# A change to a kernel

A Trainium2 kernel in Tile. Each change is traced through the code before it is run; then its result is given, and at the end why.

## The inputs

From the reference program:

~~~python
D_MODEL = 1024
BATCH = 1
SEQ = 256
DEPTH = 1
N_META = 16
BLOCK = 128
PAD_FRONT = BLOCK - N_META
HEAD_DIM = 64
FOX_HEADS = 8
SWA_Q_HEADS = 8
SWA_KV_HEADS = 2
WINDOW = 128
N_BUCKETS = 32
MAX_DISTANCE = 128
D_FF = 2816
EPS = 1e-6
NEG = -1e30
FORGET_BIAS_INIT = 2.0
FOX_W = FOX_HEADS * HEAD_DIM
SWA_QW = SWA_Q_HEADS * HEAD_DIM
SWA_KVW = SWA_KV_HEADS * HEAD_DIM
D_IN = 3 * FOX_W + FOX_HEADS + SWA_QW + 2 * SWA_KVW + 2 * D_MODEL
DEPTH_2 = 2
N_MIXERS = 2
N_A = (DEPTH_2 + 1) // 2
N_B = DEPTH_2 // 2
CHUNK = 128
A_WIDTH = D_MODEL
A_GROUPS = 8
A_GROUP_DIM = A_WIDTH // A_GROUPS
N_HEADS = 8
HEAD_DIM_2 = D_MODEL // N_HEADS // 2
V_HEAD_DIM = 2 * HEAD_DIM_2
QK_WIDTH = N_HEADS * 2 * HEAD_DIM_2
V_WIDTH = N_HEADS * V_HEAD_DIM
Q_BLOCK = 128
ROT_DIM = HEAD_DIM_2 // 4
ROPE_THETA = 500000.0
D_FF_2 = 4 * D_MODEL
PLE_DIM = 256
MAX_POS_OFFSET = 4096
RMS_EPS = 1e-6
LN_EPS = 1e-5
SUBLN_EPS = 1e-5
_drawn_inputs = setup_inputs
def setup_inputs(seed=0):
    out = dict(first_inputs(seed))
    for name, value in second_inputs(seed + 1).items():
        if name != "x":
            out[name + "_2"] = value
    return out
def setup_inputs(seed=0):
    import zlib
    import numpy as np
    out = dict(_drawn_inputs(seed))
    spreads = {}
    factors = {'forget_bias': 28.88,
     'fox_q_norm': 3.124,
     'fox_k_norm': 3.106,
     'swa_q_norm': 5.824,
     'swa_k_norm': 6.53,
     'swa_sinks': 8.0,
     'g_ple_pre_2': 4.957,
     'a_ln_g_2': 3.549,
     'a_ln_b_2': 7.77,
     'b_lam_q1_2': 8.0,
     'b_lam_k1_2': 4.471,
     'b_lam_q2_2': 8.0,
     'b_subln_g_2': 2.701,
     'ple_b_gate_2': 25.636}
    for name, (base, spread) in spreads.items():
        noise = np.random.default_rng([zlib.crc32(name.encode()), seed]).standard_normal(out[name].shape)
        drawn = base * np.exp(spread * noise) if base else spread * noise
        out[name] = __import__('jax').numpy.asarray(drawn.astype(out[name].dtype))
    for name, factor in factors.items():
        out[name] = (out[name] * factor).astype(out[name].dtype)
    return out
~~~

## The kernel

This version passes the check below. Parts that the changes do not touch are left out, as marked.

~~~python
import math
from collections import deque
from contextlib import ExitStack
import numpy as np
import concourse.bass as bass
import concourse.tile as tile
from concourse import mybir
from concourse._compat import with_exitstack
F32 = mybir.dt.float32
F32R = mybir.dt.float32r
I32 = mybir.dt.int32
ACT = mybir.ActivationFunctionType
ALU = mybir.AluOpType
PSUM = bass.MemoryType.PSUM
D = 1024
KD = 8
T = 272
M0 = 16
S = 256
# ... lines 20 to 26 stand in the diff
OH0 = 271
OH1 = 383
OHL = OH0 + OH1
TOK3 = [(0, 128), (128, 128), (256, 16)]
TOK2 = [(0, 128), (128, 128)]
PC = {}
def _pcols():
    n = 0
    for name in ["ffn1_norm", "mix_norm", "ffn2_norm"]:
        PC[name] = n
        n += 8
    for name in ["g_mix_pre", "g_mix_post", "g_ffn_pre", "g_ffn_post", "g_ple_pre", "g_ple_post", "ple_b_gate"]:
        for i in range(2):
            PC[name, i] = n
            n += 8
    for name in ["fox_q_norm", "fox_k_norm", "swa_q_norm", "swa_k_norm", "forget_bias", "subln_g"]:
        PC[name] = n
        n += 1
    for name, w in [("swa_sinks", 8), ("lam_q", 2), ("lam_k", 2), ("w_fa", 64)]:
# ... lines 46 to 49 left out
CC = {"ident": 0, "ones": 128, "bones": 256, "mask": 258, "tril": 530, "invf": 658, "sgn": 659, "end": 660}
# ... lines 51 to 82 left out
def kernel_body(ctx, tc, hT_in, w_in_all, par_in, cst_in, oh_in, tab_in, pT_in, pos_in,
                           ln_in, wsT_in, out, plan, upto=99):
    nc = tc.nc
    PEe, V, A, G = nc.tensor, nc.vector, nc.scalar, nc.gpsimd
    perm = ctx.enter_context(tc.tile_pool(name="perm", bufs=1))
    wst_p = ctx.enter_context(tc.tile_pool(name="wst", bufs=1))
    whl_p = ctx.enter_context(tc.tile_pool(name="whl", bufs=1))
    big = ctx.enter_context(tc.tile_pool(name="big", bufs=1))
    tmp = ctx.enter_context(tc.tile_pool(name="tmp", bufs=2))
    ps_p = ctx.enter_context(tc.tile_pool(name="ps", bufs=1, space=PSUM))
# ... lines 93 to 108 left out
    def prep_hi(u, n=1, dst=None):
        if u < n_units:
            h = dst if dst is not None else whl_p.tile([128, 1024], F32R, name="wh", tag="wh", bufs=LOOK + 3)
            for c in parts(n):
                A.activation(out=h[:, c], in_=stage[u][:, c], func=ACT.Copy)
            whi[u] = h
    def prep_lo(u, n=1, dst=None):
        if u < n_units:
            l = dst if dst is not None else whl_p.tile([128, 1024], F32R, name="wl", tag="wl", bufs=LOOK + 2)
# ... lines 118 to 122 left out
    def ahead(tag=None):
        hi, lo = None, None
        if tag:
            st["look"] += 1
            t = big.tile([128, 2, 1024], F32R, name="wx", tag=tag)
# ... lines 128 to 131 left out
    def ahead_at(extra, n):
        if isinstance(extra.get(n), int):
            st["look"] = extra[n]
        elif n in extra:
            ahead(extra[n])
    def need(u):
        while st["u"] <= u + st["look"]:
            ahead()
    side = []
    def start(gen):
        s = [0, gen, False]
        side.append(s)
        return s
    def step(s):
        try:
            s[0] = next(s[1])
            if s[0] is None:
                s[0] = 1
        except StopIteration:
            s[2] = True
            side.remove(s)
    def pump():
        for s in list(side):
# ... lines 155 to 157 left out
    def drain(s=None):
        if s is None:
            while side:
                for x in list(side):
                    if not x[2]:
                        step(x)
        else:
            while not s[2]:
                step(s)
    def block(name, k, m, n=1):
        pump()
        b = st["b"]
        st["b"] += n
        for i in range(n):
            plan.append((name, k, m + i))
        u, o = divmod(b, 8)
        need(u)
        return whi[u][:, o * 128:(o + n) * 128], wlo[u][:, o * 128:(o + n) * 128]
    def mm3(ps, wh, wl, xh, xl, first, last):
        PEe.matmul(ps, lhsT=wh, rhs=xh, start=first, stop=False)
        PEe.matmul(ps, lhsT=wh, rhs=xl, start=False, stop=False)
        PEe.matmul(ps, lhsT=wl, rhs=xh, start=False, stop=last)
    def mmps():
# ... lines 181 to 187 stand in the diff
            stages = [evac(m, ps[i][:, 0:ncol]) or [] for i, m in enumerate(g)]
            for j in range(max(len(x) for x in stages) - keep):
                for x in stages:
                    if j < len(x) - keep:
                        x[j]()
            for f in held:
                f()
            held[:] = [x[j] for j in range(-keep, 0) for x in stages if x]
# ... lines 196 to 202 stand in the diff
                if i >= 4 or (n == 0 and i < lead) or (len(g) == 1 and spare):
                    spare -= len(g) == 1
                    ps.append(aux("o"))
                else:
                    ps.append(mmps())
            for k in range(K):
                xh, xl = rhs(k)
                ws = []
                for i, m in enumerate(g):
                    ahead_at(extra, nb)
                    nb += 1
                    wh, wl = block(name, k, m)
                    if len(g) == 1 or k >= TUNE['first']:
                        mm3(ps[i][:, 0:ncol], wh, wl, xh, xl, k == 0, k == K - 1)
                    else:
                        ws.append(wh)
                        PEe.matmul(ps[i][:, 0:ncol], lhsT=wh, rhs=xh, start=k == 0, stop=False)
                        PEe.matmul(ps[i][:, 0:ncol], lhsT=wl, rhs=xh, start=False, stop=False)
                for i, wh in enumerate(ws):
                    PEe.matmul(ps[i][:, 0:ncol], lhsT=wh, rhs=xl, start=False, stop=k == K - 1)
            out.append((g, ps))
            if n or not late:
                for o in out:
                    take(*o)
                out = []
        for f in held:
            f()
    def slot(i, shape, dt, name):
        return big.tile(shape, dt, name=name, tag=f"slot{i}")
    def tt(shape, name, dt=F32, bufs=2):
        return tmp.tile(shape, dt, name=name, tag=name, bufs=bufs)
    def ta(shape, name):
        return tmp.tile(shape, F32, name=name, tag="ring", bufs=6)
    cst = perm.tile([128, CC["end"]], F32, name="cst")
    par = perm.tile([128, PC["end"]], F32, name="par")
    hT = perm.tile([128, KD, T], F32, name="hT")
    xt = {}
    def C(name, n, p=128):
        return cst[0:p, CC[name]:CC[name] + n]
    def P(name, j=0, n=1, p=128):
        return par[0:p, PC[name] + j:PC[name] + j + n]
# ... lines 244 to 255 left out
    ident = C("ident", 128)
    ones = C("ones", 128)
    nhalf = perm.tile([128, 32], F32, name="nhalf")
    G.memset(nhalf, -0.5)
    scrap = perm.tile([128, 1], F32, name="scrap")
    def split_x(src, gcol, hi, lo):
        A.activation(out=hi, in_=src, func=ACT.Copy, scale=gcol)
        V.scalar_tensor_tensor(out=lo, in0=src, scalar=gcol, in1=hi.bitcast(F32), op0=ALU.mult, op1=ALU.subtract)
    def split_hi(src, hi):
        A.activation(out=hi, in_=src, func=ACT.Copy)
    def split_lo(src, hi, lo):
        V.tensor_tensor(out=lo, in0=src, in1=hi.bitcast(F32), op=ALU.subtract)
    def split(src, hi, lo):
        split_hi(src, hi)
        split_lo(src, hi, lo)
    def split_xh(src, gcol, hi):
        A.activation(out=hi, in_=src, func=ACT.Copy, scale=gcol)
    def split_xl(src, gcol, hi, lo):
        V.scalar_tensor_tensor(out=lo, in0=src, scalar=gcol, in1=hi.bitcast(F32), op0=ALU.mult, op1=ALU.subtract)
    def touch(func):
        A.activation(out=scrap, in_=nhalf[:, 0:1], func=func, scale=-1.0)
    class Sq:
        def __init__(self, ncol, sep=1):
            self.n, self.ncol, self.s, self.sep, self.rest = 0, ncol, [], sep, None
        def square(self, src, s=None):
            s = s if s is not None else tt([128, self.ncol], "acc" if self.n == 0 else "sq", bufs=2 if self.n == 0 else 4)
            A.activation(out=s, in_=src, func=ACT.Square)
            if self.n == 0:
                self.acc = s
            self.s.append(s)
            self.n += 1
        def accum(self, i):
            if 0 < i < KD - self.sep:
                V.tensor_tensor(out=self.acc, in0=self.acc, in1=self.s[i], op=ALU.add)
        def later(self, first, step):
            yield first
            for i in range(1, KD - self.sep):
                self.accum(i)
                yield step
        def add(self, src):
            self.square(src)
            self.accum(self.n - 1)
    res = {}
    def norm_gen(sq, ncol, eps, waits, copy=True, only_eps=False):
        toks = TOK3 if ncol == T else TOK2
# ... lines 301 to 304 left out
        if sq.rest:
            drain(sq.rest)
        st = [sa[:, 0:1], sa[:, 1:2] if one else sb[:, 0:1], sb[:, 1:2]]
        def stat(b, src, first, last):
            c0, n = toks[b]
            PEe.matmul(st[b][0:n], lhsT=src[:, c0:c0 + n], rhs=ones[:, 0:1], start=first, stop=last)
# ... lines 311 to 333 left out
        G.tensor_tensor(out=r[:, 0:2], in0=r[:, 0:2], in1=nhalf[:, 0:2], op=ALU.pow)
# ... lines 335 to 340 left out
        for b, (c0, n) in enumerate(toks):
            PEe.matmul(rp[:, c0:c0 + n], lhsT=r[0:n, b:b + 1].to_broadcast([n, 128]), rhs=ident[0:n, 0:n], start=True, stop=True)
        res["Rp"] = rp
        if copy:
            R = tt([128, T], "R")
# ... lines 346 to 350 left out
    def xr(c0, ncol):
        h, l = xt["h"], xt["l"]
        return lambda k: (h[:, k, c0:c0 + ncol], l[:, k, c0:c0 + ncol])
    def resid(c0, gnext, sq):
        def f(m, ps):
# ... lines 356 to 358 left out
            def act():
                split_xh(h, g, hi)
                sq.square(h)
            def vec():
                split_xl(h, g, hi, lo)
                sq.accum(m)
            return [act, vec]
        return f
    def finish(c0=M0):
# ... lines 368 to 372 left out
    sq = Sq(T, 0)
# ... lines 374 to 399 left out
    def swiglu(tag, ncol, sq, gnext, after):
        c0 = T - ncol
        rg = start(norm_gen(sq, ncol, EPS, WAITS[tag]))
        per = 7 if ncol == T else 8
        ah = [slot(i, [128, per, ncol], F32R, "ah") for i in range((FF + per - 1) // per)]
        al = [slot(4 + i, [128, per, ncol], F32R, "al") for i in range((FF + per - 1) // per)]
        pend = {}
        def evac(m, ps):
            drain(rg)
            R = res["R"][:, 0:ncol]
            t = ta([128, T], "t")[:, 0:ncol]
            V.tensor_tensor(out=t, in0=ps, in1=R, op=ALU.mult)
            if m < FF:
                pend[m] = t
                return [lambda: A.activation(out=t, in_=t, func=ACT.Silu), lambda: None]
            j = m - FF
            hi, lo = ah[j // per][:, j % per], al[j // per][:, j % per]
            def product():
                V.tensor_tensor(out=t, in0=t, in1=pend.pop(j), op=ALU.mult)
            return [lambda: None, product, lambda: split_hi(t, hi), lambda: split_lo(t, hi, lo)]
        touch(ACT.Silu)
        gemm(tag + "_w_in", [[0, FF, 1, FF + 1]] + [[m] for j in range(2, FF) for m in (j, FF + j)],
             KD, xr(c0, ncol), ncol, evac, 2)
        after()
        new_x()
        sq2 = Sq(ncol, 0)
        gemm(tag + "_w_out", [[m] for m in range(KD)], FF,
             lambda k: (ah[k // per][:, k % per], al[k // per][:, k % per]), ncol, resid(c0, gnext, sq2))
# ... lines 428 to 430 left out
    def bias_vectors():
        oh = big.tile([33, OHL], F32, name="oh", tag="f")
        tab = tmp.tile([33, 8], F32, name="tab", tag="tab", bufs=1)
        G.memset(tab[32:33, :], NEG)
        G.dma_start(out=oh, in_=oh_in)
        G.dma_start(out=tab[0:32, :], in_=tab_in)
        lq = tt([64, 2], "lq", bufs=1)
        V.tensor_tensor(out=lq, in0=P("lam_q", 0, 2, 64), in1=P("lam_k", 0, 2, 64), op=ALU.mult)
        yield 24
        e = big.tile([8, OHL], F32, name="eb", tag="ep")
        for c0, n in ((0, OH0), (OH0, OH1)):
            ps = aux("t")
            PEe.matmul(ps[0:8, 0:n], lhsT=tab, rhs=oh[:, c0:c0 + n], start=True, stop=True)
            A.activation(out=e[:, c0:c0 + n], in_=ps[0:8, 0:n], func=ACT.Copy)
            yield 3
        G.dma_start(out=ebd, in_=e)
        G.dma_start(out=ebr, in_=bass.AP(ebd.tensor, ebd.offset, [[0, 128], [1, 8 * OHL]]))
        ps = aux("t")
        PEe.matmul(ps[:, 0:2], lhsT=ones[0:64, :], rhs=lq, start=True, stop=True)
        yield 3
        le = tt([128, 2], "le", bufs=1)
        A.activation(out=le, in_=ps[:, 0:2], func=ACT.Exp)
        yield 8
        lam = perm.tile([128, 2], F32, name="lam")
        V.tensor_tensor(out=lam[:, 0:1], in0=le[:, 1:2], in1=le[:, 0:1], op=ALU.subtract)
        V.tensor_scalar(out=lam[:, 0:1], in0=lam[:, 0:1], scalar1=LAMBDA_INIT, scalar2=None, op0=ALU.subtract)
        V.tensor_scalar(out=lam[:, 1:2], in0=P("subln_g"), scalar1=1.0 - LAMBDA_INIT, scalar2=None, op0=ALU.mult)
        rot["nlam"], rot["g"] = lam[:, 0:1], lam[:, 1:2]
    rot = {}
# ... lines 460 to 476 stand in the diff
        xs = xr(M0, S)
        s0 = big.tile([128, 1744], F32, name="s0", tag="slot0")
# ... lines 479 to 558 stand in the diff
            yield TUNE['fg'][0]
            A.activation(out=e, in_=e, func=ACT.Exp)
            yield TUNE['fg'][1]
            V.tensor_scalar(out=e, in0=e, scalar1=1.0, scalar2=None, op0=ALU.add)
            A.activation(out=e, in_=e, func=ACT.Ln)
            yield TUNE['fg'][2]
            V.scalar_tensor_tensor(out=e, in0=z, scalar=0.0, in1=e, op0=ALU.min, op1=ALU.subtract)
            c = ta([8, T], "fc")
# ... lines 567 to 581 stand in the diff
            for b, (t0, n) in enumerate(TOK3):
                PEe.transpose(pv[0:n, 128 * b:128 * b + 128], raw[:, t0:t0 + n], ident)
            A.activation(out=dst[:, 0:2, c0:c0 + 128], in_=pv[:, 0:256].rearrange("p (b c) -> p b c", b=2), func=ACT.Copy)
            A.activation(out=dst[0:16, 2, c0:c0 + 128], in_=pv[0:16, 256:384], func=ACT.Copy)
        def evac_v(dst):
            def f(m, ps):
                raw = big.tile([128, T], F32, name="raw", tag="sin" if m % 2 else "cos")
                evac_R(ps, raw)
# ... lines 590 to 603 stand in the diff
            heads.append((h, r, qn[r, h // 2], kn[r, h // 2], vn[:, :, 64 * h:64 * h + 64], None, of, h // 2, h % 2))
        for t in range(4):
            for j in range(2):
                r = slice(64 * j, 64 * j + 64)
                heads.append((t + 4 * j, r, qbn[r, t], kbn[r, :], vbn[:, :, 64 * j:64 * j + 64],
                              sb[j][:, t], osw, t, j))
        hs = {}
        def at_a(i):
# ... lines 612 to 628 stand in the diff
            w = 0 if bias is None else 1
            if w:
                for c0 in (144, 417):
                    G.tensor_copy(out=n[:, c0:c0 + 1], in_=nsink[:, h:h + 1])
            for b, (o0, s0_, l) in enumerate(((0, 0, 144), (145, 144, 272))):
                V.tensor_tensor_reduce(out=n[:, o0:o0 + l], in0=sc[:, s0_:s0_ + l], in1=fb[:, s0_:s0_ + l], scale=-1.0,
                                       scalar=nsink[:, h:h + 1] if w else 3e38, op0=ALU.add, op1=ALU.min,
                                       accum_out=mx[:, b:b + 1])
                A.activation(out=p[:, o0:o0 + l + w], in_=n[:, o0:o0 + l + w], func=ACT.Exp, scale=-1.0,
                             bias=mx[:, b:b + 1], accum_out=mx[:, 2 + b:3 + b])
            hs[i] = (p, mx)
        def at_b(i):
            p, mx = hs[i]
            V.reciprocal(out=mx[:, 4:6], in_=mx[:, 2:4])
            for b, (o0, l) in enumerate(((0, 144), (145, 272))):
                V.tensor_scalar(out=p[:, o0:o0 + l], in0=p[:, o0:o0 + l], scalar1=mx[:, 4 + b:5 + b], scalar2=None,
                                op0=ALU.mult)
            hs[i] = p
        def at_c(i):
            j = heads[i][8]
            p = hs[i]
            if j == 0:
                hs["o"] = aux("o")
            po = hs["o"]
            pt = aux("t")
            PEe.transpose(pt[:, 0:128], p[:, 0:128], ident)
            PEe.transpose(pt[:, 128:256], p[:, 145:273], ident)
            PEe.transpose(pt[:, 256:384], p[:, 273:401], ident)
            PEe.transpose(po[0:16, 256:384], p[:, 128:144], ident)
            PEe.transpose(po[0:16, 384:512], p[:, 401:417], ident)
            t = big.tile([128, 384], F32, name="pt", tag="pt" if i % 2 else "praw")
            tc_ = tt([16, 256], "ptc")
            A.activation(out=t, in_=pt[:, 0:384], func=ACT.Copy)
            A.activation(out=tc_, in_=po[0:16, 256:512], func=ACT.Copy)
            hs[i] = (t, tc_, po)
        def at_e(i):
            h, r, q, k, v, bias, o, t, j = heads[i]
            pt, pc, po = hs.pop(i)
            o0, o1 = po[r, 0:128], po[r, 128:256]
            PEe.matmul(o0, lhsT=v[:, 0], rhs=pt[:, 0:128], start=True, stop=False)
            PEe.matmul(o0, lhsT=v[0:16, 1], rhs=pc[:, 0:128], start=False, stop=True)
            PEe.matmul(o1, lhsT=v[:, 0], rhs=pt[:, 128:256], start=True, stop=False)
            PEe.matmul(o1, lhsT=v[:, 1], rhs=pt[:, 256:384], start=False, stop=False)
            PEe.matmul(o1, lhsT=v[0:16, 2], rhs=pc[:, 128:256], start=False, stop=True)
            if j:
                split(po[:, 0:256], o[:, 0, t], o[:, 1, t])
        def attn_gen():
            w = TUNE['at']
            at_a(0)
# ... lines 678 to 685 stand in the diff
                at_c(i)
                yield w[2]
                if i < 15:
                    at_b(i + 1)
                at_e(i)
                yield w[3]
        ag = start(attn_gen())
        def evac_gate(g):
            def f(m, ps):
                t = tt([128, T], "t")[:, 0:S]
                evac_R(ps, t)
                A.activation(out=gate[g][:, m], in_=t, func=ACT.Tanh, scale=0.5)
            return f
        gemm("wga", [[m] for m in range(KD)], KD, xs, S, evac_gate(0))
        gemm("wgb", [[m] for m in range(KD)], KD, xs, S, evac_gate(1))
        yh = slot(0, [128, KD, S], F32R, "yh")
        yl = slot(1, [128, KD, S], F32R, "yl")
        yf = slot(2, [128, KD, S], F32, "yf")
        srcs, held = (of, osw), []
        lead = TUNE['lead']
        order = [(0, m) for m in range(lead)]
        for m in range(KD):
            order += [(1, m)] + ([(0, m + lead)] if m + lead < KD else [])
        for i, (j, m) in enumerate(order):
            if i == lead:
                drain()
            ps = mmps()[:, 0:S]
            for k in range(4):
                wh, wl = block(("wbf", "wbs")[j], k, m)
                mm3(ps, wh, wl, srcs[j][:, 0, k], srcs[j][:, 1, k], k == 0, k == 3)
            if j == 0:
                V.scalar_tensor_tensor(out=yf[:, m], in0=gate[0][:, m], scalar=1.0, in1=ps, op0=ALU.add, op1=ALU.mult)
                continue
            t = ta([128, T], "t")[:, 0:S]
            V.scalar_tensor_tensor(out=t, in0=gate[1][:, m], scalar=1.0, in1=ps, op0=ALU.add, op1=ALU.mult)
            V.tensor_tensor(out=t, in0=t, in1=yf[:, m], op=ALU.add)
            split_hi(t, yh[:, m])
            if held:
                split_lo(*held.pop())
            held.append((t, yh[:, m], yl[:, m]))
        split_lo(*held.pop())
        new_x()
        sq2 = Sq(S, 0)
        gemm("w_out", [[0, 1, 2, 3], [4], [5], [6], [7]], KD, lambda k: (yh[:, k], yl[:, k]), S, resid(M0, gnext, sq2), lead=2)
        return sq2
    sq = mixer(sq, "ffn2_norm")
    if upto == 2:
        return finish()
    late = {}
    def late_loads():
        w = big.tile([128, 2, KD, 128], F32, name="wsb", tag="slot3")
        g = slot(7, [128, 2, D], F32, "lnb")
        G.dma_start(out=w[:, 0], in_=wsT_in.rearrange("p (g t) -> p g t", g=KD))
        G.dma_start(out=w[:, 1], in_=bass.AP(ln_in.tensor, ln_in.offset + 2 * D, [[0, 128], [128, KD], [1, 128]]))
        G.dma_start(out=g, in_=bass.AP(ln_in.tensor, ln_in.offset, [[0, 128], [D, 2], [1, D]]))
        V.tensor_tensor(out=w[:, 0], in0=w[:, 0], in1=C("tril", 128).unsqueeze(1).to_broadcast([128, KD, 128]), op=ALU.mult)
        pi = big.tile([128, S], I32, name="posi", tag="sin")
        G.dma_start(out=pi, in_=bass.AP(pos_in.tensor, pos_in.offset, [[0, 128], [1, S]]))
        late["pos"] = pi
        late["ws"], late["bs"], late["ln"] = w[:, 0], w[:, 1], g
    sq = swiglu("ffn2", S, sq, ("g_mix_pre", 0), late_loads)
    if upto == 3:
        return finish()
# ... lines 749 to 758 stand in the diff
        def finish(self, gnext, filler=None, catch=(), func=None):
            if func:
                touch(func)
            rg = start(norm_gen(self.sq, S, self.eps, (1, 2, 3) if filler else (0, 0, 0), False))
            if filler:
                filler()
            drain(rg)
            R = res["Rp"][:, 0:S]
            if not gnext:
                for m in range(0, KD, 2):
                    t = slot(m // 2, [128, 2, S], F32, "t2")
                    h = hs_[:, m:m + 2]
                    for j in range(m, m + 2):
                        A.activation(out=self.f[:, j], in_=self.f[:, j], func=ACT.Copy, scale=P(self.g, j))
                    V.tensor_tensor(out=t, in0=self.f[:, m:m + 2], in1=R.unsqueeze(1).to_broadcast([128, 2, S]), op=ALU.mult)
                    V.tensor_tensor(out=h, in0=h, in1=t, op=ALU.add)
# ... lines 775 to 777 left out
            sq2 = Sq(S, 0)
            st["look"] = LOOK
            for m in range(KD + 1):
                if m in catch:
                    ahead()
                if m < KD:
                    t = tt([128, T], "t")[:, 0:S]
                    h = hs_[:, m]
                    if self.raw:
                        V.scalar_tensor_tensor(out=t, in0=self.f[:, m], scalar=P(self.g, m), in1=R, op0=ALU.mult, op1=ALU.mult)
                    else:
                        V.tensor_tensor(out=t, in0=self.f[:, m], in1=R, op=ALU.mult)
                    V.tensor_tensor(out=h, in0=h, in1=t, op=ALU.add)
                    A.activation(out=xt["h"][:, m, M0:], in_=h, func=ACT.Copy, scale=P(gnext, m))
                    sq2.square(h, self.f[:, m])
                if m:
                    i = m - 1
                    V.scalar_tensor_tensor(out=xt["l"][:, i, M0:], in0=hs_[:, i], scalar=P(gnext, i),
                                           in1=xt["h"][:, i, M0:].bitcast(F32), op0=ALU.mult, op1=ALU.subtract)
            sq2.rest = start(sq2.later(*TUNE['acc'][gnext[0]]))
            return sq2
    def proj_tokens(name, m0, evac, rg, extra):
        h, l = xt["h"], xt["l"]
        ps = {(f, b): mmps() for f in range(2) for b in range(2)}
        for k in range(KD):
            ahead_at(extra, k)
            w = [block(name, k, m0 + 4 * f, 4) for f in range(2)]
            fb = [(f, b, slice(M0 + 128 * b, M0 + 128 * b + 128)) for f in range(2) for b in range(2)]
# ... lines 806 to 810 left out
        drain(rg)
        for b in range(2):
            for f in range(2):
                evac(b, f, ps[f, b])
    pl = {}
    def ple_load(i):
        raw = big.tile([128, 2, S], F32, name="praw", tag="praw")
        G.dma_start(out=raw, in_=pT_in[:, i * 2 * S:(i + 1) * 2 * S].rearrange("p (k t) -> p k t", k=2))
        pl["p"] = big.tile([128, 2, 2, S], F32R, name="pT", tag="pT")
        split(raw, pl["p"][:, 0], pl["p"][:, 1])
        pl["e"] = big.tile([128, KD, S], F32, name="ep", tag="ep")
    def ple_proj(i, ms):
        def evac(m, ps):
            A.activation(out=pl["e"][:, m], in_=ps, func=ACT.Copy)
# ... lines 825 to 831 stand in the diff
            V.tensor_tensor(out=t, in0=ps, in1=res["R"][:, 0:S], op=ALU.mult)
            def product():
                V.tensor_tensor(out=po.f[:, m], in0=t, in1=pl["e"][:, m], op=ALU.mult)
# ... lines 835 to 841 stand in the diff
        ah = [slot(j, [128, 8, S], F32R, "rh") for j in range(4)]
        al = [slot(4 + j, [128, 8, S], F32R, "rl") for j in range(4)]
        def evac(m, ps):
            t = ta([128, T], "t")[:, 0:S]
            V.tensor_scalar(out=t, in0=ps, scalar1=0.0, scalar2=None, op0=ALU.max)
            hi, lo = ah[m // 8][:, m % 8], al[m // 8][:, m % 8]
            return [lambda: A.activation(out=t, in_=t, func=ACT.Square), lambda: split_hi(t, hi),
                    lambda: split_lo(t, hi, lo)]
        gemm(("up", i), [[0, 1, 2, 3, 4]] + [[m] for m in range(5, FF2)], KD, xr(M0, S), S, evac, 1)
        after()
        drain(rg)
        po = Post(("g_ffn_post", i), eps=res["e"])
        gemm(("down", i), [[m] for m in range(KD)], FF2, lambda k: (ah[k // 8][:, k % 8], al[k // 8][:, k % 8]), S, po.evac, 0,
             TUNE["x_dn"])
        return po.finish(("g_ple_pre", i), lambda: ple_proj(i, range(4, 8)), (), ACT.Sigmoid)
    def gmlp(sq):
        rg = start(norm_gen(sq, S, EPS, WAITS['gmlp']))
        touch(ACT.Gelu_apprx_tanh)
        v = slot(1, [128, 2, D], F32, "gv")
        u = slot(0, [128, KD, S], F32, "gu")
        yh = slot(2, [128, KD, S], F32R, "gyh")
        yl = slot(4, [128, KD, S], F32R, "gyl")
        ws, bs, ln = late["ws"], late["bs"], late["ln"]
        def evac_v(b, f, ps):
            A.activation(out=v[:, b, 512 * f:512 * f + 512], in_=ps, func=ACT.Gelu_apprx_tanh, scale=res["r"][:, b:b + 1])
        proj_tokens("a_w_in", 8, evac_v, rg, TUNE["x_gv"])
        def layernorm():
            yield 2
            for b in range(2):
# ... lines 871 to 875 left out
                V.tensor_scalar(out=mv[:, 2:3], in0=mv[:, 1:2], scalar1=1e-5, scalar2=None, op0=ALU.add)
                G.tensor_tensor(out=mv[:, 2:3], in0=mv[:, 2:3], in1=nhalf[:, 0:1], op=ALU.pow)
# ... lines 878 to 882 left out
                V.tensor_tensor(out=v[:, b], in0=v[:, b], in1=ln[:, 1], op=ALU.add)
                yield 3
        lg = start(layernorm())
        def spatial(g, ps):
            for b in range(2):
                PEe.matmul(ps[:, 128 * b:128 * b + 128], lhsT=v[:, b, 128 * g:128 * g + 128], rhs=ws[:, g], start=True, stop=True)
            t = ta([128, T], "s")[:, 0:S]
            def mix():
                V.tensor_tensor(out=t.rearrange("p (b c) -> p b c", b=2), in0=ps[:, 0:S].rearrange("p (b c) -> p b c", b=2),
                                in1=bs[:, g].unsqueeze(1).to_broadcast([128, 2, 128]), op=ALU.add)
                V.tensor_tensor(out=t, in0=t, in1=u[:, g], op=ALU.mult)
                split_hi(t, yh[:, g])
            return [mix, lambda: split_lo(t, yh[:, g], yl[:, g])]
        def evac_u(m, ps):
            t = tt([128, T], "t")[:, 0:S]
            V.tensor_tensor(out=t, in0=ps, in1=res["R"][:, 0:S], op=ALU.mult)
            A.activation(out=u[:, m], in_=t, func=ACT.Gelu_apprx_tanh)
            if m >= 4:
                drain(lg)
                return spatial(m - 4, aux("o"))
        gemm("a_w_in", [[m] for m in range(KD)], KD, xr(M0, S), S, evac_u, 2, TUNE['x_ai'])
        mixed = [4]
        def rest():
            last = None
            for g, t in ((4, "o"), (5, "o"), (6, "s"), (7, "t")):
                mix, lo = spatial(g, aux(t))
# ... lines 909 to 922 left out
        po = Post(("g_mix_post", 0))
        gemm("a_w_out", [[0, 1, 2]] + [[m] for m in range(3, KD)], KD, mixed_tile, S, po.evac, 1, TUNE["x_ao"])
        return po.finish(("g_ffn_pre", 0), lambda: ple_proj(0, range(4)))
    sq = gmlp(sq)
# ... lines 927 to 932 left out
        V.tensor_copy(out=a, in_=pi)
        cos = big.tile([128, S], F32, name="cos", tag="cos")
        sin = big.tile([128, S], F32, name="sin", tag="sin")
        V.tensor_scalar(out=a, in0=a, scalar1=C("invf", 1), scalar2=None, op0=ALU.mult)
        V.tensor_scalar(out=n, in0=a, scalar1=1.0 / (2 * math.pi), scalar2=12582912.0, op0=ALU.mult, op1=ALU.add)
        V.tensor_scalar(out=n, in0=n, scalar1=12582912.0, scalar2=None, op0=ALU.subtract)
# ... lines 939 to 944 left out
        V.tensor_scalar(out=a, in0=a, scalar1=3.1415925, scalar2=-3.1415925, op0=ALU.min, op1=ALU.max)
        yield 6
        A.activation(out=sin, in_=a, func=ACT.Sin)
        A.activation(out=t, in_=a, func=ACT.Sin, scale=0.5)
        yield 6
        V.tensor_tensor(out=t, in0=t, in1=t, op=ALU.mult)
        V.tensor_scalar(out=cos, in0=t, scalar1=-2.0, scalar2=1.0, op0=ALU.mult, op1=ALU.add)
        V.tensor_scalar(out=sin, in0=sin, scalar1=C("sgn", 1), scalar2=None, op0=ALU.mult)
        rot["c"], rot["s"] = cos, sin
    sq = sqrelu(0, sq, lambda: start(rotary_tables()))
    if upto == 5:
        return finish()
    sq = ple(0, sq, ("g_mix_pre", 1))
    if upto == 6:
        return finish()
    def diff(sq):
# ... lines 961 to 971 left out
        R = res["R"][:, 0:S]
        rc, rs = rot["c"], rot["s"]
        V.tensor_tensor(out=rc, in0=rc, in1=R, op=ALU.mult)
        V.tensor_tensor(out=rs, in0=rs, in1=R, op=ALU.mult)
        swap = list(range(8, 16)) + list(range(8)) + list(range(16, 32))
        def dt(i, shape, name):
            return big.tile(shape, F32, name=name, tag=f"slot{i}")
# ... lines 979 to 991 left out
        def head(h):
            wk = work[h % 2]
# ... lines 994 to 997 left out
            sc = [aux("s"), aux("t")]
# ... lines 999 to 1022 left out
            pt = aux("o")
            for j in range(3):
                PEe.transpose(pt[:, 128 * j:128 * j + 128], pr[0][:, 128 * j:128 * j + 128], ident)
            at = pr[1]
            A.activation(out=at, in_=pt[:, 0:384], func=ACT.Copy)
            yield w[3]
            po = aux("o")
# ... lines 1030 to 1039 left out
            for b in range(2):
                A.activation(out=o[:, 128 * b:128 * b + 128], in_=po[:, 128 * b:128 * b + 128], func=ACT.Copy,
                             scale=mx[:, 12 + b:13 + b])
# ... lines 1043 to 1058 left out
        po = Post(("g_mix_post", 1))
        ple_load(1)
        def heads(k):
            drain(gens[k])
            return oh_[:, k], ol_[:, k]
        gemm("w_o", FIRST4, KD, heads, S, po.evac, 1, TUNE["x_wo"])
        drain()
        return po.finish(("g_ffn_pre", 1), lambda: ple_proj(1, range(4)))
    sq = diff(sq)
    if upto == 7:
        return finish()
    sq = sqrelu(1, sq, lambda: None)
# ... lines 1071 to 1073 left out
def _pack(inputs, plan, n_units):
# ... lines 1075 to 1116 left out
    pT = f("p_2")[:, 0].transpose(2, 0, 1).reshape(2, 128, 2, S).transpose(1, 2, 0, 3).reshape(128, 2 * 2 * S)
# ... lines 1118 to 1124 left out
def _build(shapes, upto=99):
    import concourse.bacc as _bacc
    nc = _bacc.Bacc("TRN2", target_bir_lowering=False, num_devices=1)
    args = [nc.dram_tensor(f"in_{n}_dram", s, mybir.dt.from_np(np.dtype(d)), kind="ExternalInput").ap()
            for n, (s, d) in zip(_NAMES, shapes)]
    args.append(nc.dram_tensor("out_0_dram", (D, S), F32, kind="ExternalOutput").ap())
# ... lines 1131 to 1142 left out
~~~

## The check

Each version is built for the chip and then run in the instruction-level simulator with its race detector on. The run must end, and the outputs must be finite and agree with the reference within bounds. A version can fail by a data race, a semaphore race, a deadlock, NaN or inf, wrong values, a read of memory that it has not written, or a refusal by the build. The simulator fills memory that was never written with NaN and refuses most reads of bytes that still belong to an earlier tile. Tile gives a tile its slot at its first write; tiles of one tag take their slots in the order in which the code first writes them, while other ready work may be reordered; a deadlock over slots is found when the kernel is built.

## Change 1, to the kernel above

~~~diff
--- before.py
+++ after.py
@@ -20,7 +20,7 @@
 FF = 22
 FF2 = 32
 NEG = -1e30
-TUNE = {'headl': (7, 3, 4, 3, 6, 2), 'x_gv': {4: 'slot5'}, 'x_dv': {}, 'x_ai': {44: 3}, 'rest': 2, 'lead': 4, 'acc': {'g_ffn_pre': (14, 6), 'g_ple_pre': (12, 2), 'g_mix_pre': (3, 1)}, 'first': 2, 'hn': {16: 28, 10: 22}, 'hs': 9, 'at': (5, 2, 5, 1), 'tb': (20,), 'fg': (2, 2, 2, 2), 'head': (8, 4, 6, 3, 11, 6), 'head0': 8, 'x_wo': {36: 'slot6', 44: 'slot3', 52: 'slot7'}, 'x_ao': {32: 'slot6', 40: 'slot3', 56: 'slot7'}, 'x_dn': {233: 'slot0', 237: 'slot4', 241: 'slot1'}, 'x_pg': {48: 1}, 'catch': (2, 4, 7)}
+TUNE = {'ht': 2, 'late': True, 'sep': 3, 'headl': (7, 5, 4, 3, 8, 4), 'x_gv': {4: 'slot5'}, 'x_dv': {}, 'x_ai': {44: 3}, 'rest': 2, 'lead': 4, 'acc': {'g_ffn_pre': (14, 6), 'g_ple_pre': (12, 2), 'g_mix_pre': (3, 1)}, 'first': 2, 'hn': {16: 28, 10: 22}, 'hs': 9, 'at': (5, 2, 5, 1), 'tb': (20,), 'fg': (2, 2, 2, 2), 'head': (6, 4, 6, 3, 12, 6), 'head0': 8, 'x_wo': {44: 'slot3', 52: 'slot7'}, 'x_ao': {32: 'slot6', 40: 'slot3', 56: 'slot7'}, 'x_dn': {233: 'slot0', 237: 'slot4', 241: 'slot1'}, 'x_pg': {48: 1}, 'catch': (2, 4, 7)}
 WAITS = {'ffn1': (31, 1, 5), 'ffn2': (32, 5, 5), 'mix': (24, 1, 5), 'gmlp': (9, 1, 2), 'diff': (13, 1, 2), 'ple': (34, 1, 8), 'up': (64, 1, 1)}
 EPS = 1e-6
 LAMBDA_INIT = 0.8 - 0.6 * math.exp(-0.3 * 1)
@@ -181,7 +181,7 @@
         return ps_p.tile([128, 512], F32, name="mm", tag="mm", bufs=4)
     def aux(tag):
         return ps_p.tile([128, 512], F32, name="x" + tag, tag="x" + tag, bufs=2 if tag == "o" else 1)
-    def gemm(name, groups, K, rhs, ncol, evac, spare=0, extra=(), keep=1, lead=0):
+    def gemm(name, groups, K, rhs, ncol, evac, spare=0, extra=(), keep=1, lead=0, late=True):
         held, out, nb = [], [], 0
         extra = dict(extra)
         def take(g, ps):
@@ -196,7 +196,7 @@
             if len(g) > 1:
                 while held:
                     held.pop(0)()
-        late = spare > 0
+        late = late and spare > 0
         for n, g in enumerate(groups):
             ps = []
             for i in range(len(g)):
@@ -460,17 +460,26 @@
     sq = swiglu("ffn1", T, sq, "mix_norm", lambda: start(bias_vectors()))
     if upto == 1:
         return finish()
-    idr = perm.tile([16, 16], F32R, name="idr")
-    V.tensor_copy(out=idr, in_=ident[0:16, 0:16])
-    sel = perm.tile([16, 1024], F32R, name="sel")
-    V.tensor_copy(out=sel.rearrange("p (c j) -> p c j", j=64), in_=ident[0:16, 0:16].unsqueeze(2).to_broadcast([16, 16, 64]))
+    idr = perm.tile([48, 16], F32R, name="idr")
+    sel = perm.tile([48, 1024], F32R, name="sel")
+    G.memset(idr[0:32].bitcast(F32), 0.0)
+    G.memset(sel[0:32].bitcast(F32), 0.0)
+    for p in (0, 32):
+        i16 = ident[p:p + 16, p:p + 16]
+        V.tensor_copy(out=idr[p:p + 16], in_=i16)
+        V.tensor_copy(out=sel[p:p + 16].rearrange("p (c j) -> p c j", j=64), in_=i16.unsqueeze(2).to_broadcast([16, 16, 64]))
+    pick = perm.tile([128, 30], F32R, name="pick")
+    G.memset(pick.bitcast(F32), 0.0)
+    V.tensor_copy(out=pick[:, 14:16], in_=C("bones", 2))
     gq = perm.tile([128, 2], F32, name="gq")
     V.tensor_scalar(out=gq[:, 0:1], in0=P("fox_q_norm"), scalar1=0.125, scalar2=None, op0=ALU.mult)
     V.tensor_scalar(out=gq[:, 1:2], in0=P("swa_q_norm"), scalar1=0.125, scalar2=None, op0=ALU.mult)
     nsink = perm.tile([128, 8], F32, name="nsink")
     V.tensor_scalar(out=nsink, in0=P("swa_sinks", 0, 8), scalar1=-1.0, scalar2=None, op0=ALU.mult)
-    wfa = perm.tile([128, 2, 64], F32R, name="wfa")
-    split(P("w_fa", 0, 64), wfa[:, 0], wfa[:, 1])
+    wfa = perm.tile([128, KD, 40], F32R, name="wfa")
+    G.memset(wfa.bitcast(F32), 0.0)
+    w_fa = P("w_fa", 0, 64).rearrange("p (k c) -> p k c", c=8)
+    split(w_fa, wfa[:, :, 0:8], wfa[:, :, 32:40])
     def mixer(sq, gnext):
         rg = start(norm_gen(sq, T, EPS, WAITS['mix']))
         x = xr(0, T)
@@ -479,80 +488,98 @@
         kn = s0[:, 0:1088].rearrange("p (k t) -> p k t", k=4)
         kbn = s0[:, 1088:1360]
         vbn = s0[:, 1360:1744].rearrange("p (k t) -> p k t", k=3)
-        qn = slot(1, [128, 4, T], F32, "qn")
+        qs = slot(1, [128, 8, S], F32, "qn")
+        qn, qbn = qs[:, 0:4], qs[:, 4:8]
         vn = slot(2, [128, 3, 512], F32, "vn")
-        gate = [slot(3, [128, 8, S], F32, "ga"), slot(4, [128, 8, S], F32, "gb")]
-        of = slot(5, [128, 2, 4, S], F32R, "of")
-        osw = slot(6, [128, 2, 4, S], F32R, "osw")
         sb = [slot(7, [128, 4, 416], F32, "sb"), big.tile([128, 4, 416], F32, name="sbf", tag="f")]
-        qbn = big.tile([128, 4, T], F32, name="qbn", tag="ep")
-        hnk = big.tile([16, 4, T], F32R, name="hnk", tag="pT")
-        nck = hnk[0:8, 2:4]
+        hnk = big.tile([48, 2, T], F32R, name="hnk", tag="pT")
+        hh, nck = hnk[:, 0], hnk[0:40, 1]
+        G.memset(hnk[0:32].bitcast(F32), 0.0)
         def evac_R(ps, out):
             V.tensor_tensor(out=out, in0=ps, in1=res["R"][:, T - ps.shape[1]:], op=ALU.mult)
+        squares = []
         class HeadNorm:
-            def __init__(self):
-                self.dst, self.g, self.sp = [], [], None
+            def __init__(self, rows, ncol, before=None):
+                self.rows, self.ncol, self.toks = rows, ncol, TOK3 if ncol == T else TOK2
+                self.dst, self.g, self.sp, self.before, self.taken = [], [], None, before, False
             def add(self, ps, dst, gcol):
                 drain(rg)
+                if len(squares) > 3:
+                    drain(squares[-4])
                 evac_R(ps, dst)
-                s = ta([128, T], "hsq")
+                i = len(self.dst)
+                hl = slot(3 + len(squares) % 4, [128, 2, self.ncol], F32R, "hl")
+                s = ta([128, T], "hsq")[:, 0:self.ncol]
                 A.activation(out=s, in_=dst, func=ACT.Square)
+                split(s, hl[:, 0], hl[:, 1])
                 self.dst.append(dst)
                 self.g.append(gcol)
-                return start(self.stat(len(self.dst) - 1, s))
-            def stat(self, i, s):
+                squares.append(start(self.stat(i, hl)))
+            def stat(self, i, hl):
                 yield TUNE['hs'] + 2 * (i % 4)
+                while self.before and not self.before.taken:
+                    yield 1
                 if self.sp is None:
                     self.sp = aux("s")
-                for b, (c0, n) in enumerate(TOK3):
-                    o = self.rows * b + 2 * i
-                    PEe.matmul(self.sp[0:n, o:o + 2], lhsT=s[:, c0:c0 + n], rhs=C("bones", 2), start=True, stop=True)
+                for j in range(2):
+                    PEe.matmul(self.sp[0:16, 0:self.ncol], lhsT=pick[:, 14 - 2 * i:30 - 2 * i], rhs=hl[:, j],
+                               start=i + j == 0, stop=2 * i + j == self.rows - 1)
             def gen(self):
                 r = self.rows
+                mine = squares[-(r // 2):]
+                while not all(x[2] for x in mine):
+                    yield 1
+                a = ta([16, T], "hm")[0:r, 0:self.ncol]
+                A.activation(out=a, in_=self.sp[0:r, 0:self.ncol], func=ACT.Copy, scale=1.0 / 64)
+                self.taken = True
+                yield TUNE['ht']
                 m = tt([128, 48], "hm", bufs=1)
-                for n, o, c in ((128, 0, 2 * r), (16, 2 * r, r)):
-                    V.tensor_scalar(out=m[0:n, o:o + c], in0=self.sp[0:n, o:o + c], scalar1=1.0 / 64, scalar2=EPS,
-                                    op0=ALU.mult, op1=ALU.add)
+                pt = aux("t")
+                for b, (c0, n) in enumerate(self.toks):
+                    PEe.transpose(pt[0:n, r * b:r * b + r], a[:, c0:c0 + n], ident[0:r, 0:r])
+                for n, o, c in ((128, 0, 2 * r), (16, 2 * r, r))[0:len(self.toks) - 1]:
+                    V.tensor_scalar(out=m[0:n, o:o + c], in0=pt[0:n, o:o + c], scalar1=EPS, scalar2=None, op0=ALU.add)
                     G.tensor_tensor(out=m[0:n, o:o + c], in0=m[0:n, o:o + c], in1=nhalf[0:n, 0:c], op=ALU.pow)
                 yield TUNE['hn'][r]
                 ph = aux("t")
-                for b, (c0, n) in enumerate(TOK3):
+                for b, (c0, n) in enumerate(self.toks):
                     PEe.transpose(ph[0:r, c0:c0 + n], m[0:n, r * b:r * b + r], ident[0:n, 0:n])
-                hh = hnk[:, 0:2]
-                split(ph[0:r, 0:T], hh[0:r, 0], hh[0:r, 1])
+                c = slice(0, self.ncol)
+                split(ph[0:r, c], hh[0:r, c], hh[32:32 + r, c])
                 yield 4
                 for i, (dst, g) in enumerate(zip(self.dst, self.g)):
                     pb = aux("o")
-                    e = sel[0:r, 128 * i:128 * i + 128]
-                    PEe.matmul(pb[:, 0:T], lhsT=e, rhs=hh[0:r, 0], start=True, stop=False)
-                    PEe.matmul(pb[:, 0:T], lhsT=e, rhs=hh[0:r, 1], start=False, stop=True)
-                    V.scalar_tensor_tensor(out=dst, in0=dst, scalar=g, in1=pb[:, 0:T], op0=ALU.mult, op1=ALU.mult)
+                    PEe.matmul(pb[:, c], lhsT=sel[:, 128 * i:128 * i + 128], rhs=hh[:, c], start=True, stop=True)
+                    V.scalar_tensor_tensor(out=dst, in0=dst, scalar=g, in1=pb[:, c], op0=ALU.mult, op1=ALU.mult)
                     yield 2
         def table():
             yield TUNE['tb'][0]
             touch(ACT.Exp)
         start(table())
-        hn = HeadNorm()
-        hn.rows = 16
-        pend = []
-        gemm("wk", [[0, 1, 2, 3]], KD, x, T, lambda m, ps: pend.append(hn.add(ps, kn[:, m], P("fox_k_norm"))))
-        gemm("wq", [[m] for m in range(4)], KD, x, T, lambda m, ps: pend.append(hn.add(ps, qn[:, m], gq[:, 0:1])))
+        hk = HeadNorm(10, T)
+        hq = HeadNorm(16, S, hk)
+        gemm("wk", [[0, 1, 2, 3]], KD, x, T, lambda m, ps: hk.add(ps, kn[:, m], P("fox_k_norm")))
+        gemm("wkb", [[0]], KD, x, T, lambda m, ps: hk.add(ps, kbn, P("swa_k_norm")))
+        kg = start(hk.gen())
+        gemm("wq", [[m] for m in range(4)], KD, xs, S, lambda m, ps: hq.add(ps, qn[:, m], gq[:, 0:1]))
+        gemm("wqb", [[m] for m in range(4)], KD, xs, S, lambda m, ps: hq.add(ps, qbn[:, m], gq[:, 1:2]))
         for j in range(2):
             d, o = sb[j], ebr.offset + 4 * j * OHL
             for dst, off, step, n in ((d[:, :, 0:144], 127, 8 * OHL - 1, 144), (d[:, :, 144:160], 0, 8 * OHL, 16),
                                       (d[:, :, 160:416], OH0 + 127, 8 * OHL - 1, 256)):
                 nc.sync.dma_start(out=dst, in_=bass.AP(ebr.tensor, o + off, [[step, 128], [OHL, 4], [1, n]]))
+        drain(kg)
+        qg = start(hq.gen())
         pf = mmps()
         for k in range(KD):
             xh, xl = x(k)
-            mm3(pf[0:8, 0:T], wfa[:, 0, 8 * k:8 * k + 8], wfa[:, 1, 8 * k:8 * k + 8], xh, xl, k == 0, k == KD - 1)
-        for g in pend:
-            drain(g)
-        hg = start(hn.gen())
+            PEe.matmul(pf[0:40, 0:T], lhsT=wfa[:, k], rhs=xh, start=k == 0, stop=False)
+            PEe.matmul(pf[0:40, 0:T], lhsT=wfa[:, k], rhs=xl, start=False, stop=k == KD - 1)
         def forget():
             z = ta([8, T], "fz")
-            V.tensor_tensor(out=z, in0=pf[0:8, 0:T], in1=res["R"][0:8, :], op=ALU.mult)
+            A.activation(out=z, in_=pf[0:8, 0:T], func=ACT.Copy)
+            V.tensor_tensor(out=z, in0=z, in1=pf[32:40, 0:T], op=ALU.add)
+            V.tensor_tensor(out=z, in0=z, in1=res["R"][0:8, :], op=ALU.mult)
             V.tensor_scalar(out=z, in0=z, scalar1=P("forget_bias", 0, 1, 8), scalar2=None, op0=ALU.add)
             e = ta([8, T], "fe")
             V.scalar_tensor_tensor(out=e, in0=z, scalar=-1.0, in1=z, op0=ALU.mult, op1=ALU.min)
@@ -567,15 +594,10 @@
             V.tensor_tensor_scan(out=c, data0=ones[0:8, 0:1].to_broadcast([8, T]), data1=e, initial=0.0, op0=ALU.mult, op1=ALU.add)
             yield TUNE['fg'][3]
             V.tensor_scalar(out=c, in0=c, scalar1=-1.0, scalar2=None, op0=ALU.mult)
-            split(c, nck[:, 0], nck[:, 1])
+            split(c, nck[0:8], nck[32:40])
             yield 4
             touch(ACT.Tanh)
         start(forget())
-        hn2 = HeadNorm()
-        hn2.rows = 10
-        pend = []
-        gemm("wqb", [[m] for m in range(4)], KD, x, T, lambda m, ps: pend.append(hn2.add(ps, qbn[:, m], gq[:, 1:2])))
-        gemm("wkb", [[0]], KD, x, T, lambda m, ps: pend.append(hn2.add(ps, kbn, P("swa_k_norm"))))
         def v_gen(raw, dst, c0):
             yield 3
             pv = aux("t")
@@ -590,14 +612,11 @@
                 start(v_gen(raw, dst, 128 * m))
             return f
         gemm("wvb", [[0]], KD, x, T, evac_v(vbn))
-        for g in pend:
-            drain(g)
-        drain(hg)
-        hg2 = start(hn2.gen())
         gemm("wv", [[m] for m in range(4)], KD, x, T, evac_v(vn))
-        for s in list(side):
-            if s is not hg2:
-                drain(s)
+        drain()
+        gate = [slot(3, [128, 8, S], F32, "ga"), slot(4, [128, 8, S], F32, "gb")]
+        of = slot(5, [128, 2, 4, S], F32R, "of")
+        osw = slot(6, [128, 2, 4, S], F32R, "osw")
         heads = []
         for h in range(8):
             r = slice(64 * (h % 2), 64 * (h % 2) + 64)
@@ -612,17 +631,15 @@
             h, r, q, k, v, bias, o, t, j = heads[i]
             if bias is None:
                 pb = mmps()
-                e8 = idr[0:8, h:h + 1].to_broadcast([8, 128])
-                PEe.matmul(pb[:, 0:T], lhsT=e8, rhs=nck[:, 0], start=True, stop=False)
-                PEe.matmul(pb[:, 0:T], lhsT=e8, rhs=nck[:, 1], start=False, stop=True)
+                PEe.matmul(pb[:, 0:T], lhsT=idr[0:40, h:h + 1].to_broadcast([40, 128]), rhs=nck, start=True, stop=True)
                 fb = ta([128, 416], "fb")
                 V.tensor_tensor(out=fb[:, 0:144], in0=pb[:, 0:144], in1=C("mask", 272)[:, 128:272], op=ALU.add)
                 V.tensor_tensor(out=fb[:, 144:416], in0=pb[:, 0:272], in1=C("mask", 272), op=ALU.add)
             else:
                 fb = bias
             sc = aux("s")
-            PEe.matmul(sc[:, 0:144], lhsT=q[:, 16:144], rhs=k[:, 0:144], start=True, stop=True)
-            PEe.matmul(sc[:, 144:416], lhsT=q[:, 144:272], rhs=k, start=True, stop=True)
+            PEe.matmul(sc[:, 0:144], lhsT=q[:, 0:128], rhs=k[:, 0:144], start=True, stop=True)
+            PEe.matmul(sc[:, 144:416], lhsT=q[:, 128:256], rhs=k, start=True, stop=True)
             n = ta([128, 418], "ns")
             p = ta([128, 418], "pr")
             mx = tt([128, 8], "mx")
@@ -678,8 +695,6 @@
             yield w[0]
             at_b(0)
             for i in range(16):
-                if i == 7:
-                    drain(hg2)
                 if i < 15:
                     at_a(i + 1)
                     yield w[1]
@@ -749,10 +764,10 @@
     FIRST4 = [[0, 1, 2, 3]] + [[m] for m in range(4, KD)]
     hs_ = hT[:, :, M0:]
     class Post:
-        def __init__(self, gpost, raw=False, eps=EPS):
+        def __init__(self, gpost, raw=0, eps=EPS):
             self.g, self.raw, self.eps = gpost, raw, eps
             self.f = big.tile([128, KD, S], F32, name="f", tag="f")
-            self.sq = Sq(S, 3 if raw else 1)
+            self.sq = Sq(S, raw or 1)
         def evac(self, m, ps):
             self.sq.add(ps)
             A.activation(out=self.f[:, m], in_=ps, func=ACT.Copy, scale=P(self.g, m))
@@ -825,7 +840,7 @@
         gemm(("proj", i), [[m] for m in ms], 2, lambda k: (pl["p"][:, 0, k], pl["p"][:, 1, k]), S, evac)
     def ple(i, sq, gnext):
         rg = start(norm_gen(sq, S, EPS, WAITS['ple']))
-        po = Post(("g_ple_post", i), True)
+        po = Post(("g_ple_post", i), TUNE['sep'])
         def evac(m, ps):
             drain(rg)
             t = ta([128, T], "t")[:, 0:S]
@@ -835,7 +850,7 @@
                 po.sq.square(po.f[:, m])
             return [lambda: A.activation(out=t, in_=t, func=ACT.Sigmoid, bias=P(("ple_b_gate", i), m)), product,
                     lambda: po.sq.accum(m)]
-        gemm(("pgate", i), [[0, 1, 2, 3, 4], [5], [6], [7]], KD, xr(M0, S), S, evac, 1, TUNE["x_pg"], 2)
+        gemm(("pgate", i), [[0, 1, 2, 3, 4], [5], [6], [7]], KD, xr(M0, S), S, evac, 1, TUNE["x_pg"], 2, late=TUNE["late"])
         return po.finish(gnext, None, TUNE["catch"])
     def sqrelu(i, sq, after):
         rg = start(norm_gen(sq, S, EPS, WAITS['up'], only_eps=True))
~~~

### Trace

**Step 1. The hunks in order.**
- `TUNE`: new `ht`, `late`, `sep`; changed `headl` and `head`; `x_wo` loses `36: 'slot6'`.
- `gemm`: new parameter `late=True`; `late = late and spare > 0`.
- Setup: `idr` becomes [48,16], `sel` [48,1024], with zeroed rows 0 to 31 and identities at rows 0 and 32; `pick` [128,30] is new; `wfa` becomes [128,8,40].
- Mixer tiles: `qs` in slot1; `hnk` [48,2,T] in tag `pT`; `gate`, `of`, `osw` move below `drain()`; `qbn` leaves tag `ep`.
- `HeadNorm`: squares are split into `hl` in slot3 to slot6; the sums accumulate in `sp[0:16]` (bank `xs`); `gen` transposes through `xt`; the broadcast becomes one 48-row matmul.
- Order: wk, wkb, wq, wqb, then `pf` with 40 rows; `forget` reads `pf[32:40]`.
- `at_a`: 40-row broadcast matmul; `q` is indexed from 0.
- `attn_gen` loses `drain(hg2)`; `Post` takes `raw` as a number; `ple` passes `late`.

**Step 2. `pick` windows.** The ones block sits at columns 14:16 of 30. For i=0 the window is 14:30, so the block is at output rows 0 and 1. For i=4 it is 6:22, giving rows 8 and 9. For i=7 it is 0:16, giving rows 14 and 15. All windows have 16 columns. `start=i + j == 0` holds once. `stop=2 * i + j == self.rows - 1` is met at i=4, j=1 for 10 rows and at i=7, j=1 for 16. The zeros of other windows add harmlessly.

**Step 3. Can a later stat be issued before the first one?** The four wk stats start together with waits 9, 11, 13, 15. The wkb group pumps eight times before stat 4 starts, with wait 9. The body of `pump` is left out, but if it counts down by one, stat 3 has about eight left and stat 4 about ten, so the order holds. `drain(squares[-4])` finishes stat 0 before stat 4 is added. The q stats start eight pumps apart with waits 9 to 15, so they fire near 9, 19, 29, 39, 41: ordered.

**Step 4. Can the draining spin for ever on `before.taken`?** `drain(s)` steps only s. The first q stat drained is `squares[5]`, at the fifth q add, some 40 pumps after `kg` starts. The adds before it drain `squares[1]` to `squares[4]`, so all k stats are done by the fourth add at the latest, and the eight pumps after it let `kg` set `self.taken = True`. No spin there. `squares[-(r // 2):]` is evaluated at the first step of `kg`, a pump inside wq before any q add, where the list has five entries.

**Step 5. `hl` slots and `xs`.** Index n takes slot `3 + n % 4`; its earlier holder is n−4, which is drained before the new write. `gate`, `of` and `osw` are first written after `drain()`. `hq.sp` is first written once `taken` shows the read of `hk.sp` is issued. No slot cycle appears.

**Step 6. Forget matmul.** `wfa` columns 0:8 hold the high part, 32:40 the low part, the rest is memset. `pf[0:40]` is written by `start=k == 0` to the last k. `V.tensor_tensor(out=z, in0=z, in1=pf[32:40, 0:T]...)` takes one PSUM input; the other is in SBUF. The cross-quadrant hang in the Trainium skill's VectorE page needs two SBUF inputs with different starts, so it does not apply. In `split(c, nck[0:8], nck[32:40])` both SBUF inputs start at partition 0.

**Step 7. Who writes all 40 rows of `nck`?** `G.memset(hnk[0:32].bitcast(F32), 0.0)` covers rows 0 to 31 of both planes. Rows 0:8 and 32:40 come from `split`. The operand `hnk[0:40, 1]` is therefore written in full.

**Step 8. Who writes all 48 rows of `hh`?** The consumer is `PEe.matmul(pb[:, c], lhsT=sel[:, 128 * i:128 * i + 128], rhs=hh[:, c]...)`, and `hh = hnk[:, 0]` has 48 partitions. The writers are the memset (rows 0:32) and `split(ph[0:r, c], hh[0:r, c], hh[32:32 + r, c])`.
- For `hq`, r=16: rows 32:48 are written, columns 0:256. All rows are covered.
- For `hk`, r=10: rows 0:10 and 32:42 are written. Rows 42 to 47 have no writer.

Does some earlier q pass fill rows 42:48? `drain(kg)` stands before `qg = start(hq.gen())`, so `hk.gen` runs first and to its end. No memset names rows 32:48 of `hnk`, and no other printed line writes plane 0. The hole is real for all five k matmuls, six rows by 272 columns.

**Step 9. Does the zero in `sel` save it?** `sel` row 32+p is one only in columns 64p to 64p+63. Rows 42 to 47 are one at columns 640 and up, while the k pass uses 0 to 639, so their weights are zero. The matmul still reads the bytes, and zero times NaN is NaN, which would spread to every element of `pb` and, through `V.scalar_tensor_tensor(out=dst...)`, to all of `kn` and `kbn`.

**Step 10. What lies in those bytes?** The printed users of tag `pT` are `hnk` and, later, `pl["p"]`, so `hnk` is its first shown tile. Rows 42:48 are then memory nobody has written. If an unprinted tile did use the slot earlier, the bytes would belong to that tile and the read would be refused. Either case is a read of data this tile never wrote.

**Step 11. The rest, briefly.** `sel` and `idr` rows 32:48 come whole from the p=32 copy, since `ident[32:48, 32:48]` is an identity. `q[:, 0:128]` and `q[:, 128:256]` match the 256-column `qs`. `hm` for r=10 uses `m[0:16, 20:30]` only with three token blocks. The sb DMAs now come later than before. `sep` 3 equals the old value. `x_wo` only drops a prefetch slot. Whether the builder accepts a float32 memset through `bitcast` on tiles that matmuls read as F32R is something the Trainium skill does not say.

**Step 12. Weighing.** The hole in rows 42:48 is certain on every schedule and is met at the first k broadcast matmul in the mixer. Nothing else found is certain. The forecast is a failure by reading never-written memory, with NaN as the visible companion.

Verdict before the run: it reads memory that it has not written, or goes out of bounds (chance of passing: 5 in 100).

### Result

The version read memory that it had not written, or went out of bounds.

~~~text
RuntimeError: Attempt to read data for sbuf tensor hnk_2492 (id: 308) accessed memory that's partially uninitialized
~~~

## Trying a fix

Step 8 found it. The partly uninitialized `hnk` is read as `rhs=hh[:, c]`: with r=10 no line writes rows 42 to 47 of `hh`. The memset must cover all 48 rows; `idr`, `sel`, `wfa` and `nck[0:40]` have no such gap.

~~~diff
--- before.py
+++ after.py
@@ -495,5 +495,5 @@
         hnk = big.tile([48, 2, T], F32R, name="hnk", tag="pT")
         hh, nck = hnk[:, 0], hnk[0:40, 1]
-        G.memset(hnk[0:32].bitcast(F32), 0.0)
+        G.memset(hnk.bitcast(F32), 0.0)
         def evac_R(ps, out):
             V.tensor_tensor(out=out, in0=ps, in1=res["R"][:, T - ps.shape[1]:], op=ALU.mult)
~~~

The whole tile is zeroed before `split` writes its live rows, so rows 42 to 47 give zero times zero in the k pass and are overwritten in the q pass. The form matches the memsets of `pick` and `wfa`, and no tile grows. The run stopped at this read, so a later fault in the reordered mixer, over values, may still be hidden; none is visible in the printed lines. Chance of passing: 87 in 100.

The patched version passed the check.

The run confirms that writing rows 42 to 47 ends the refusal and that no second fault stops the check; the patched version was not run on a chip. The patch cures the fault and gives up no part of the change, only a taller memset. "The memset must cover all 48 rows" is too strong: cutting the matmul to `sel[0:32 + r, ...]` and `hh[0:32 + r, c]` would mend it too, untested.

## Why change 1 failed

The rule is the simulator's, as the check states it: a matmul's operand has to be written in every row it reads, whatever the weights. Before the change, `hh[0:r, 0]` and `hh[0:r, 1]` were read by two matmuls, each over exactly the r rows that `split` had written.

For a chip the code leaves it open: finite leftovers would vanish against the zero weights, while a leftover NaN or inf would spoil `kn` and `kbn` (not run).

The trace in hindsight. The forecast of a failure was right, and step 8 decided it. Step 3 rested on the left-out body of `pump`, and step 10 partly on unprinted users of tag `pT`; the message settles the latter on the side of unwritten bytes. Step 11's doubt about a float32 `memset` through `bitcast` is settled for build and simulator, since the patched version does it and passes. Step 12's NaN is not shown by the run, which stopped at the read.

To carry over. When a matmul is widened to a fixed row count over a tile that passes of different height fill, count the rows the shortest pass and the memset write; zero weights do not excuse unwritten rows from the check.
